# A change to a kernel

A Trainium2 kernel in Tile. Each change is traced through the code before it is run; then its result is given, and at the end why.

## The inputs

From the reference program:

~~~python
D_MODEL = 1024
BATCH = 1
SEQ = 256
DEPTH = 2
CHUNK = 64
N_A = DEPTH // 2
N_B = DEPTH - N_A
RET_HEADS = 4
RET_QK_DIM = D_MODEL // RET_HEADS
RET_V_DIM = 2 * D_MODEL // RET_HEADS
ROPE_BASE = 10000.0
FOX_HEADS = 16
FOX_HEAD_DIM = D_MODEL // FOX_HEADS
Q_BLOCK = 128
FORGET_BIAS = 3.0
D_FF = 2816
N_EXPERTS = 8
TOP_K = 2
D_FF_EXPERT = 3584
N_DENSE = (DEPTH + 1) // 2
N_MOE = DEPTH // 2
EPS = 1e-6
kernel_name = "yoco_retention_fox_moe_trunk"
_drawn_inputs = setup_inputs
def setup_inputs(seed: int = 0) -> dict:
    key = jax.random.key(seed)
    ks = jax.random.split(key, 32)
    D = D_MODEL
    f32 = jnp.float32
    def nrm(k, shape):
        return jax.random.normal(k, shape, f32)
    def w(k, shape, fan_in, scale=1.0):
        return nrm(k, shape) * (scale * fan_in ** -0.5)
    return {
        "x": nrm(ks[0], (BATCH, SEQ, D)),
        "c": nrm(ks[1], (BATCH, D)),
        "ada_w": w(ks[2], (DEPTH, D, 6 * D), D, 0.5),
        "ada_b": 0.02 * nrm(ks[3], (DEPTH, 6 * D)),
        "norm_g": 1.0 + 0.01 * nrm(ks[4], (DEPTH, 2, D)),
        "ret_w_in": w(ks[5], (N_A, D, 6 * D), D),
        "ret_w_o": w(ks[6], (N_A, 2 * D, D), 2 * D),
        "kv_ada_w": w(ks[7], (D, 2 * D), D, 0.5),
        "kv_ada_b": 0.02 * nrm(ks[8], (2 * D,)),
        "kv_norm_g": 1.0 + 0.01 * nrm(ks[9], (D,)),
        "fox_w_kv": w(ks[10], (D, 2 * D), D),
        "fox_w_f": w(ks[11], (D, FOX_HEADS), D),
        "fox_b_f": FORGET_BIAS + 0.1 * nrm(ks[12], (FOX_HEADS,)),
        "fox_w_qg": w(ks[13], (N_B, D, 2 * D), D),
        "fox_w_o": w(ks[14], (N_B, D, D), D),
        "ffn_w_gate": w(ks[15], (N_DENSE, D, D_FF), D),
        "ffn_w_up": w(ks[16], (N_DENSE, D, D_FF), D),
        "ffn_w_down": w(ks[17], (N_DENSE, D_FF, D), D_FF),
        "router_w": w(ks[18], (N_MOE, D, N_EXPERTS), D),
        "router_b": 0.01 * nrm(ks[19], (N_MOE, N_EXPERTS)),
        "moe_w_gate": w(ks[20], (N_MOE, N_EXPERTS, D, D_FF_EXPERT), D),
        "moe_w_up": w(ks[21], (N_MOE, N_EXPERTS, D, D_FF_EXPERT), D),
        "moe_w_down": w(ks[22], (N_MOE, N_EXPERTS, D_FF_EXPERT, D), D_FF_EXPERT),
        "final_ada_w": w(ks[23], (D, 2 * D), D, 0.5),
        "final_ada_b": 0.02 * nrm(ks[24], (2 * D,)),
        "final_norm_g": 1.0 + 0.01 * nrm(ks[25], (D,)),
    }
def setup_inputs(seed=0):
    import zlib
    import numpy as np
    out = dict(_drawn_inputs(seed))
    spreads = {}
    factors = {'norm_g': 4.051,
     'kv_ada_b': 7.619,
     'kv_norm_g': 8.0,
     'fox_w_f': 3.667,
     'fox_b_f': 8.0,
     'router_b': 4.41,
     'final_norm_g': 34.59,
     'final_ada_b': 2.995}
    for name, (base, spread) in spreads.items():
        noise = np.random.default_rng([zlib.crc32(name.encode()), seed]).standard_normal(out[name].shape)
        drawn = base * np.exp(spread * noise) if base else spread * noise
        out[name] = __import__('jax').numpy.asarray(drawn.astype(out[name].dtype))
    for name, factor in factors.items():
        out[name] = (out[name] * factor).astype(out[name].dtype)
    return out
~~~

## The kernel

This version passes the check below. Parts that the changes do not touch are left out, as marked.

~~~python
from contextlib import ExitStack
from functools import partial
import numpy as np
import concourse.bass as bass
import concourse.tile as tile
from concourse import mybir
from concourse._compat import with_exitstack
F32 = mybir.dt.float32
F32R = mybir.dt.float32r
I32 = mybir.dt.int32
AF = mybir.ActivationFunctionType
OP = mybir.AluOpType
AX = mybir.AxisListType
PSUM = bass.MemoryType.PSUM
D, S, KT, TT = 1024, 256, 8, 2
EPS = 1e-6
RH, CHUNK = 4, 64
FH = 16
DFF, NE, DFE = 2816, 8, 3584
NEG = -1e30
def constants():
    f = np.float32
    half = 128
# ... lines 24 to 41 left out
def trunk(ctx: ExitStack, tc: tile.TileContext, x, c, ada_w, ada_b, norm_g, ret_w_in, ret_w_o,
# ... lines 43 to 46 left out
    mm, vec, act = nc.tensor.matmul, nc.vector, nc.scalar
    def pool(name, bufs=1, **kw):
        return tc.tile_pool(name=name, bufs=bufs, reuse_waits="tile", **kw)
    keep = ctx.enter_context(pool("keep"))
    ps = ctx.enter_context(pool("ps", space=PSUM))
    wp = ctx.enter_context(pool("wp"))
    BANKS = {"mm": 4, "at": 4}
    def bank(shape, name="pm", tag="mm"):
        return ps.tile(shape, F32, tag=tag, bufs=BANKS[tag], name=name)
    def row_bcast(src, offset, n):
        return bass.AP(tensor=src.tensor, offset=src.offset + offset, ap=[[0, 128], [1, n]])
    def rearr(src, offset, pitch, kt, n):
        return bass.AP(tensor=src.tensor, offset=src.offset + offset,
                       ap=[[pitch, 128], [128 * pitch, kt], [1, n]])
    class Ring:
        def __init__(self, tag, dtype, n):
            self.tag, self.dtype, self.n = tag, dtype, 0
            self.base, self.more, self.phase = [(wp, n)], [], None
        def extend(self, p, n, phase):
            self.more, self.phase, self.n = [(p, n)], phase, 0
        def size(self, phase):
            return sum(k for _, k in self.slots(phase))
        def slots(self, phase):
            return (self.more if phase is not None and phase == self.phase else []) + self.base
        def tile(self, shape, phase=None):
            slots = self.slots(phase)
            i = self.n % sum(k for _, k in slots)
            self.n += 1
            for p, k in slots:
                if i < k:
                    return p.tile(shape, self.dtype, tag=self.tag, bufs=k, name=self.tag)
                i -= k
    NR, NW = 4, 6
    rawr, hir, lor = Ring("raw", F32, NR), Ring("whi", F32R, NW), Ring("wlo", F32R, NW)
    class Stream:
        def __init__(self):
            self.items, self.loaded, self.used, self.h = [], 0, 0, 0
            self.raws, self.made = {}, []
        def load(self, upto):
            while self.loaded < min(upto, len(self.items)):
                it = self.items[self.loaded]
                raw = rawr.tile(it["shape"], it.get("phase"))
                nc.sync.dma_start(raw, it["src"])
                self.raws[self.loaded] = raw
                self.loaded += 1
        def step(self, later):
# ... lines 93 to 109 left out
            else:
                hi = hir.tile(hs, it["phase"])
                act.copy(hi, part)
                lo = lor.tile(hs, it["phase"])
# ... lines 114 to 118 left out
        def done(self):
            del self.raws[self.used]
            self.used += 1
        def fill(self, spare=2, steps=3):
            later = []
            while self.used < len(self.items) and steps > 0:
                it = self.items[self.used]
                held = sum(lo is not None for _, lo in self.made)
                if "use" not in it and held >= hir.size(it["phase"]) - spare:
                    break
                self.step(later)
                steps -= 1
            return later
        def half(self, fill=True):
            while not self.made:
                self.start()
            w = self.made.pop(0)
            later = self.fill() if fill else []
            tick()
            for f in later:
                f()
            return w
        def start(self):
            later = []
            self.step(later)
            for f in later:
                f()
    stream = Stream()
    side, queue = [], []
    def tick():
        for g in side[::-1]:
            if next(g, "end") == "end":
                side.remove(g)
        if queue:
            g = queue.pop(0)
            if next(g, "end") != "end":
                side.append(g)
    def flush():
        while side or queue:
            tick()
    def split(hi, lo, src):
        act.copy(hi, src)
        vec.tensor_tensor(lo, src, hi.bitcast(F32), op=OP.subtract)
    p1 = ctx.enter_context(ExitStack())
    np1 = p1.enter_context(pool("np1"))
    rpool = lambda name, bufs=1: pool(name, bufs, side="right")
    order = ctx.enter_context(ExitStack())
    order.enter_context(tc.manual_schedule())
    xin_pool = ctx.enter_context(ExitStack())
    xp = xin_pool.enter_context(rpool("xp"))
    crow = xp.tile([8, 128], F32, name="crow")
    nc.sync.dma_start(crow, c.rearrange("b (k p) -> (b k) p", p=128))
    cm = keep.tile([128, 904], F32, name="cm")
    nc.sync.dma_start(cm[:, :256], misc[:, :256])
    ident, ones, tri, stri, iota = (cm[:, i * 128:(i + 1) * 128] for i in range(5))
    fmask, prio = cm[:, 640:896], cm[:, 896:904]
    xt = xp.tile([128, TT, D], F32, name="xt")
    nc.sync.dma_start(xt, x.rearrange("b (t p) d -> p (b t) d", p=128))
    invd = keep.tile([128, 1], F32, name="invd")
    vec.memset(invd, 1.0 / D)
    epsc = keep.tile([128, 1], F32, name="epsc")
    vec.memset(epsc, EPS)
    csil = keep.tile([128, KT], F32, name="csil")
    vcol = keep.tile([128, 152], F32, name="vcol")
    ng = lambda i: vcol[:, 112 + i * 8:120 + i * 8]
    kvg = vcol[:, 144:152]
    hT = np1.tile([128, KT, S], F32, name="hT")
    wf = keep.tile([128, KT, FH], F32, name="wf")
    bf = keep.tile([128, FH], F32, name="bf")
    rw = keep.tile([128, KT, NE], F32, name="rw")
    rb_ = keep.tile([NE, 1], F32, name="rb_")
    cols, rowp, early_rows = {}, [], []
    def ada_add(acc, raw, kt, kt0=0):
        if kt == kt0:
            vec.tensor_scalar(acc, raw[:, kt % 2, :], csil[:, kt:kt + 1], None, op0=OP.mult)
        else:
            vec.scalar_tensor_tensor(acc, raw[:, kt % 2, :], csil[:, kt:kt + 1], acc, op0=OP.mult, op1=OP.add)
    def ada_acc():
        return np1.tile([128, D], F32, tag="adaacc", bufs=4, name="adaacc")
    def ada_col(acc, key, bias):
        yield
        pc = bank([128, 8], name="pc", tag="at")
        for i in range(8):
            mm(pc[:, i:i + 1], acc[:, i * 128:(i + 1) * 128], ones[:, 0:1], start=True, stop=True)
        yield
        t = keep.tile([128, 8], F32, name=f"ada_{key}")
        vec.tensor_tensor(t, pc, bias, op=OP.add)
        cols[key] = t
    def ada_row(acc, key, off, plus, times):
        t = keep.tile([128, D], F32, name=key)
        off_t = rowp[0].tile([128, D], F32, tag="rowb", name="rowb")
# ... lines 210 to 212 left out
        for n in range(2):
            sl = slice(n * 512, (n + 1) * 512)
            pr = bank([128, 512], name="pr", tag="at")
            mm(pr, ones, acc[:, n * 512:(n + 1) * 512], start=True, stop=True)
            vec.scalar_tensor_tensor(t[:, sl], pr, plus, off_t[:, sl], op0=OP.add, op1=OP.add)
        if times is not None:
            g = rowp[0].tile([128, D], F32, tag="rowb", name="rowg")
# ... lines 220 to 225 left out
    ONPE, EARLY, MID = (0, 2), 5, 4
    def col_sum(m, block, v, start, stop):
        if start and m % 4 == 0:
            pcs.append(bank([128, 4], name="pc", tag="at"))
        mm(pcs[m // 4][:, m % 4:m % 4 + 1], block, v, start=start and m % 4 == 0, stop=stop, skip_group_check=True)
    def first_items(name):
        src, off, pitch, _ = ada_src(0, name)
        acc = first[name] = ada_acc()
        on_pe = ONPE if name == "sh1" else ()
        def use(raw, kt):
            if kt in on_pe:
                for m in range(8):
                    col_sum(m, raw[:, kt % 2, m * 128:(m + 1) * 128], csil[:, kt:kt + 1], kt == on_pe[0], False)
                return
            if name == "sc1" or kt < KT - 2:
                ada_add(acc, raw, kt, 1 if 0 in on_pe else 0)
                return
            sl = slice(kt % 2 * 512, kt % 2 * 512 + 512)
            for k in range(2):
                vec.scalar_tensor_tensor(acc[:, sl], raw[:, k, sl], csil[:, KT - 2 + k:KT - 1 + k], acc[:, sl],
                                         op0=OP.mult, op1=OP.add)
        return [dict(src=rearr(src, off + s * 256 * pitch, pitch, 2, D), shape=[128, 2, D],
                     use=lambda raw, k, s=s: use(raw, 2 * s + k)) for s in range(4)]
    ADA = ("sh1", "sc1", "g1", "sh2", "sc2", "g2")
    def ada_src(l, name):
        i = ADA.index(name)
        return ada_w, l * D * 6 * D + i * D, 6 * D, vcol[:, l * 48 + i * 8:l * 48 + i * 8 + 8]
    kept = []
    def gap():
        if kept:
            g = kept.pop(0)
            next(g)
            next(g)
            queue.insert(0, g)
    def ada_items(src, offset, pitch, finish, keep_back=False, rows=False):
        hold = {}
        def use(raw, kt):
# ... lines 263 to 265 left out
            if kt == KT - 1:
                def late():
                    yield
                    yield
                    yield from finish(hold["acc"])
                if rows and not rowp:
                    early_rows.append(finish(hold["acc"]))
                elif keep_back:
                    kept.append(finish(hold["acc"]))
                else:
                    side.append(late())
        return [dict(src=rearr(src, offset + s * 256 * pitch, pitch, 2, D), shape=[128, 2, D],
                     use=lambda raw, k, s=s: use(raw, 2 * s + k)) for s in range(4)]
    def ada_cols(l, name, keep_back=False):
        src, off, pitch, bias = ada_src(l, name)
        return ada_items(src, off, pitch, lambda acc: ada_col(acc, f"{name}_{l}", bias), keep_back)
    def kv_cols(i, key, keep_back=False):
        return ada_items(kv_ada_w, i * D, 2 * D,
                         lambda acc: ada_col(acc, key, vcol[:, 96 + i * 8:104 + i * 8]), keep_back)
    def rows(src, off, pitch, key, bias, plus, times):
        return ada_items(src, off, pitch, lambda acc: ada_row(acc, key, bias, plus, times), rows=True)
    def gain(key, g, name):
        t = keep.tile([128, KT], F32, name=name)
        vec.scalar_tensor_tensor(t, cols[key], 1.0, g, op0=OP.add, op1=OP.mult)
        return t
    K8, K4, K2 = ([128, KT, 256], "n"), ([128, 4, 512], "k"), ([128, 2, D], "n")
    def want(src, offset, pitch, kind, phase=None, native=False):
        shape, by = kind
        return [dict(src=rearr(src, offset, pitch, shape[1], shape[2]), shape=shape, by=by, phase=phase,
                     native=native)]
    def want4(src, offset, pitch, phase=None):
        return sum((want(src, offset + hf * 512 * pitch, pitch, K4, phase) for hf in range(2)), [])
    def mixed(weights, others, lo, hi):
        res, done = [], 0
        for i, w in enumerate(weights):
            res.append(w)
            upto = min(len(others), max(0, -(-len(others) * (i + 1 - lo) // max(1, hi - lo))))
            res += others[done:upto]
            done = max(done, upto)
        return res + others[done:]
    NJ, EJ = DFF // 256, DFE // 512
    PLAIN = ()
    MORE = (4, 1)
    SPREAD = (3, 74)
    KEEP = (False,)
# ... lines 311 to 329 left out
    for j in range(4):
        wx += want(fox_w_o, j * 256 * D, D, K2)
    stream.items += first_items("sc1") + first_items("sh1")
    stream.items.insert(7, wr.pop(0))
    stream.items += mixed(
        wr + wf_ + wx,
        ada_cols(0, "g1") + ada_cols(0, "sh2") + ada_cols(0, "sc2") + ada_cols(0, "g2", True)
# ... lines 337 to 342 left out
    for i in range(NE * EJ + 1):
        if i < NE * EJ:
            e, j = divmod(i, EJ)
            stream.items += want4(moe_w_gate, e * D * DFE + j * 512, DFE, "moe")
            stream.items += want4(moe_w_up, e * D * DFE + j * 512, DFE, "moe")
        if i:
            for hf in range(2):
                stream.items += want(moe_w_down, ((i - 1) * 512 + hf * 256) * D, D, K2, "moe",
                                     (i - 1) % EJ in PLAIN)
    def rsqrt(p, v, shape, name):
        iv = p.tile(shape, I32, name=name + "i", tag="rs_i", bufs=2)
        y = p.tile(shape, F32, name=name + "y", tag="rs_y", bufs=2)
        t = p.tile(shape, F32, name=name + "t", tag="rs_t", bufs=2)
        vec.tensor_scalar(iv, v.bitcast(I32), 1, None, op0=OP.logical_shift_right)
        vec.tensor_scalar(iv, iv, -1.0, 1597463007.0, op0=OP.mult, op1=OP.add)
        g = iv.bitcast(F32)
        for _ in range(3):
# ... lines 360 to 364 left out
    def newton(r, u, v):
        vec.reciprocal(r, v)
        vec.tensor_tensor(u, u, r, op=OP.mult)
        vec.tensor_tensor(u, u, r, op=OP.mult)
        vec.scalar_tensor_tensor(r, u, 1.5, r, op0=OP.add, op1=OP.mult)
    class Norm:
        def __init__(self, p):
            self.p, self.sq, self.n = p, [], 0
            self.st = bank([128, TT], name="st", tag="at")
            self.v = p.tile([128, TT], F32, name="nv")
            act.activation(self.v[:, 0:1], epsc, AF.Sqrt)
        def square(self, kt):
            sq = self.p.tile([128, S], F32, tag="mt", bufs=8, name="sq")
            act.activation(sq, hT[:, kt, :], AF.Square)
            self.sq.append(sq)
        def sum(self, upto=KT):
            while self.n < min(upto, len(self.sq)):
                for t in range(TT):
                    mm(self.st[:, t:t + 1], self.sq[self.n][:, t * 128:(t + 1) * 128], invd,
                       start=(self.n == 0 and t == 0), stop=(self.n == KT - 1), skip_group_check=True)
                self.n += 1
        def finish(self, fillers=(gap, gap)):
# ... lines 387 to 391 left out
            r = p.tile([128, TT], F32, name="nr")
            u = p.tile([128, TT], F32, name="nu")
            vec.tensor_scalar(u, self.st, EPS, -0.5, op0=OP.add, op1=OP.mult)
            newton(r, u, v)
            dg = p.tile([128, TT, 128], F32, name="dg")
            for t in range(TT):
                vec.tensor_scalar(dg[:, t, :], ident, r[:, t:t + 1], None, op0=OP.mult)
            self.rb = bank([128, S], name="rb", tag="at")
            mm(self.rb, ones, dg.rearrange("p t k -> p (t k)"), start=True, stop=True)
            fillers[1]()
        def modulate(self, g, sh, hi, lo=None):
            ts = []
            for kt in range(KT):
                t = self.p.tile([128, S], F32, tag="mt", bufs=8, name="mt")
                ts.append(t)
                vec.scalar_tensor_tensor(t, hT[:, kt, :], g[:, kt:kt + 1], self.rb, op0=OP.mult, op1=OP.mult)
            yield
            for kt, t in enumerate(ts):
                act.activation(hi[:, kt, :], t, AF.Identity, bias=sh[:, kt:kt + 1])
            if lo is not None:
                for kt, t in enumerate(ts):
                    vec.scalar_tensor_tensor(lo[:, kt, :], t, sh[:, kt:kt + 1], hi[:, kt, :].bitcast(F32),
                                             op0=OP.add, op1=OP.subtract)
                    yield
    def run(gen):
        for _ in gen:
            pass
    PASSES = ((0, 0), (1, 0), (0, 1))
    def proj_b(dst, xs, first=False):
        if first:
            w = [stream.half(), stream.half()]
            for i, (a, b) in enumerate(PASSES):
                for kt in range(KT):
                    for j in range(2):
                        mm(dst[:, j, :], w[j][a][:, kt, :], xs[b][:, kt, :], start=(kt + i + j == 0),
                           stop=(i == 2 and kt == KT - 1), skip_group_check=True)
            return
        for j in range(2):
            w = stream.half()
            for i, (a, b) in enumerate(PASSES):
                for kt in range(KT):
                    mm(dst[:, j, :], w[a][:, kt, :], xs[b][:, kt, :],
                       start=(kt == 0 and i == 0), stop=(kt == KT - 1 and i == 2))
    def proj_a(dsts, w, xs, kt0, nk, first, last):
        for t, dst in enumerate(dsts):
            for k in range(nk):
                for i, (a, b) in enumerate(PASSES):
                    mm(dst, xs[b][:, kt0 + k, t * 128:t * 128 + 128], w[a][:, k, :],
                       start=(first and k == 0 and i == 0), stop=(last and k == nk - 1 and i == 2))
    def proj_a4(dsts, xs):
        for i in range(4):
            proj_a(dsts, stream.half(), xs, i * 2, 2, i == 0, i == 3)
    def out_acc(acc, xs, nk, first, last, gcol=None, norm=None):
        for nt in range(KT):
            if nt % 4 == 0:
                w = stream.half(not last or nt == 0)
            for k in range(nk):
                for i, (a, b) in enumerate(PASSES):
                    mm(acc[nt // 2][:, nt % 2, :], w[a][:, k, nt % 4 * 128:nt % 4 * 128 + 128], xs[b][:, k, :],
                       start=(first and nt % 2 == 0 and k == 0 and i == 0),
                       stop=(last and k == nk - 1 and i == 2), skip_group_check=True)
            if last:
                if nt % 2:
                    for m in (nt - 1, nt):
                        vec.scalar_tensor_tensor(hT[:, m, :], acc[m // 2][:, m % 2, :], gcol[:, m:m + 1],
                                                 hT[:, m, :], op0=OP.mult, op1=OP.add)
                        norm.square(m)
                norm.sum(nt - 2)
    def accs():
        return [bank([128, 2, S], name=f"acc{i}") for i in range(4)]
    vrow = xp.tile([128, 2, 128], F32, name="vrow")
# ... lines 463 to 465 left out
    act.dma_start(vrow[96:112, 0, :], kv_ada_b.rearrange("(k p) -> k p", p=128))
    stream.load(NR)
    pv = bank([128, KT], tag="at")
    nc.tensor.transpose(pv, crow, ident[0:8, 0:8])
    act.activation(csil, pv, AF.Silu)
    norm = Norm(np1)
    for kt in range(0, KT, 2):
        px = bank([128, 2, S], name="px")
        for j in range(2):
            for t in range(TT):
                nc.tensor.transpose(px[:, j, t * 128:(t + 1) * 128],
                                    xt[:, t, (kt + j) * 128:(kt + j + 1) * 128], ident)
        act.copy(hT[:, kt:kt + 2, :], px)
        norm.square(kt)
        norm.square(kt + 1)
        norm.sum(kt)
    for _ in range(4):
        stream.start()
    norm.finish()
    pv = bank([128, 152], tag="at")
    nc.tensor.transpose(pv[:, 112:152], vrow[0:40, 1, :], ident[0:40, 0:40])
    nc.tensor.transpose(pv[:, 0:112], vrow[0:112, 0, :], ident[0:112, 0:112])
    act.copy(vcol, pv)
    for _ in range(EARLY):
        stream.start()
    g = ada_col(first["sc1"], "sc1_0", vcol[:, 8:16])
    next(g)
    next(g)
    for _ in range(MID):
        stream.start()
    run(g)
    xin_pool.close()
    with ExitStack() as st:
        rp = st.enter_context(rpool("rp"))
        ah = rp.tile([128, KT, S], F32R, name="ah")
        al = rp.tile([128, KT, S], F32R, name="al")
        sh = keep.tile([128, KT], F32, name="ada_sh1_0")
        shift = norm.modulate(gain("sc1_0", ng(0), "G00"), sh, ah, al)
        next(shift)
        for _ in range(10 - EARLY - MID):
            stream.start()
        los = []
        stream.step(los)
        stream.step(los)
        stream.start()
        stream.start()
        for m in range(8):
            col_sum(m, first["sh1"][:, m * 128:(m + 1) * 128], ones[:, 0:1], False, True)
        for n, pc in enumerate(pcs):
            vec.tensor_tensor(sh[:, n * 4:n * 4 + 4], pc, vcol[:, n * 4:n * 4 + 4], op=OP.add)
            los[n]()
        run(shift)
        rot = rp.tile([128, 2, S], F32, name="rot")
        act.dma_start(rot, rope)
        xs = (ah, al)
        zs = {}
        def rotary(name, first=False):
            pq = bank([128, 2, S], name="pq")
            proj_b(pq, xs, first)
            t1 = rp.tile([128, 2, S], F32, tag="rt1", name="rt1")
            t2 = rp.tile([128, 2, S], F32, tag="rt2", name="rt2")
            q = rp.tile([128, 2, S], F32, tag=name, bufs=2, name=name)
            vec.tensor_tensor(t1, pq, rot[:, None, 0, :].to_broadcast([128, 2, S]), op=OP.mult)
            vec.tensor_tensor(t2, pq, rot[:, None, 1, :].to_broadcast([128, 2, S]), op=OP.mult)
            vec.tensor_tensor(q[:, 0, :], t1[:, 0, :], t2[:, 1, :], op=OP.subtract)
            vec.tensor_tensor(q[:, 1, :], t1[:, 1, :], t2[:, 0, :], op=OP.add)
            return q
        def token_major(name, fn):
            dst = [bank([128, 512], name="pa") for _ in range(TT)]
            proj_a4(dst, xs)
            o = rp.tile([128, TT, 512], F32, tag=name, bufs=2, name=name)
            for t in range(TT):
                act.activation(o[:, t, :], dst[t], fn)
            return o
        def mix(h, q, k, v, sg, dec):
# ... lines 541 to 545 left out
            sd = rp.tile([128, 384], F32, tag="sd", bufs=1, name="sd")
# ... lines 547 to 550 left out
            mm(po[0], sd[:, 0:128], v[:, 0, :], start=True, stop=True)
            mm(po[1], sd[:, 128:256], v[:, 0, :], start=True, stop=False)
            mm(po[1], sd[:, 256:384], v[:, 1, :], start=False, stop=True)
            mv = rp.tile([128, TT, 2], F32, tag="mv", bufs=2, name="mv")
            for t in range(TT):
                bs = rp.tile([128, 6], F32, tag="bs", bufs=2, name="bs")
                vec.bn_stats(bs, po[t])
                vec.bn_aggr(mv[:, t, :], bs)
            var = rp.tile([128, TT], F32, tag="var", bufs=2, name="var")
# ... lines 560 to 568 left out
            zh = rp.tile([128, 4, S], F32R, tag="zh", bufs=3, name="zh")
            zl = rp.tile([128, 4, S], F32R, tag="zl", bufs=3, name="zl")
# ... lines 571 to 579 left out
        for h in range(RH):
# ... lines 581 to 586 left out
            dec = rp.tile([128, 384], F32, tag="dec", bufs=2, name="dec")
# ... lines 588 to 592 left out
        for h in range(RH):
            for kk in range(0, 4, 2):
                last = h == RH - 1 and kk == 2
                if last:
                    flush()
                    norm = Norm(np1)
                zh, zl = zs[h]
                out_acc(acc, (zh[:, kk:kk + 2, :], zl[:, kk:kk + 2, :]), 2, h == 0 and kk == 0, last,
                        cols.get("g1_0"), norm)
        norm.finish()
    with ExitStack() as st:
        fp = st.enter_context(rpool("fp"))
        mh = fp.tile([128, KT, S], F32R, name="mh")
        ml = fp.tile([128, KT, S], F32R, name="ml")
        run(norm.modulate(gain("sc2_0", ng(1), "G01"), cols["sh2_0"], mh, ml))
        xs = (mh, ml)
        acc = accs()
        hid = []
        for j in range(NJ + 1):
            if j < NJ:
                pg = bank([128, 2, S], name="pg", tag="at")
                proj_b(pg, xs, j == 0)
                hd = fp.tile([128, 2, S], F32, tag="hd", bufs=2, name="hd")
                act.activation(hd, pg, AF.Silu)
                pu = bank([128, 2, S], name="pu", tag="at")
                proj_b(pu, xs)
                vec.tensor_tensor(hd, pu, hd, op=OP.mult)
                hh = fp.tile([128, 2, S], F32R, tag="hh", bufs=2, name="hh")
                hl = fp.tile([128, 2, S], F32R, tag="hl", bufs=2, name="hl")
# ... lines 622 to 630 left out
    with ExitStack() as st:
        xp2 = st.enter_context(rpool("xp2"))
        kh = xp2.tile([128, KT, S], F32R, tag="kh", name="kh")
        kl = xp2.tile([128, KT, S], F32R, tag="kl", name="kl")
        qh = xp2.tile([128, KT, S], F32R, name="qh")
        ql = xp2.tile([128, KT, S], F32R, name="ql")
        rowp.append(xp2)
        side += early_rows
        Gk, Gq = gain("kvsc", kvg, "Gkv"), gain("sc1_1", ng(2), "G10")
        run(norm.modulate(Gk, cols["kvsh"], kh, kl))
        kv, xs = (kh, kl), (qh, ql)
        S3 = [128, TT, FH]
        Ft = xp2.tile(S3, F32, name="Ft")
        Fh = xp2.tile([FH, S], F32R, name="Fh")
        Fl = xp2.tile([FH, S], F32R, name="Fl")
        nsel = xp2.tile([FH, FH], F32R, name="nsel")
        wfh = xp2.tile([128, KT, FH], F32R, name="wfh")
        wfl = xp2.tile([128, KT, FH], F32R, name="wfl")
        def forget():
            pfT = bank([FH, S], name="pfT", tag="at")
            for i, (a, b) in enumerate(PASSES):
                for kt in range(KT):
                    mm(pfT, (wfh, wfl)[a][:, kt, :], kv[b][:, kt, :], start=(i == 0 and kt == 0),
                       stop=(i == 2 and kt == KT - 1))
            fT = xp2.tile([128, S], F32, tag="fz2", bufs=2, name="fT")[0:FH, :]
            act.copy(fT, pfT)
            yield
            yield
# ... lines 659 to 661 left out
            fz, fa, fe, fu, fl, fr = (xp2.tile(S3, F32, name=n) for n in ("fz", "fa", "fe", "fu", "fl", "fr"))
# ... lines 663 to 683 left out
            mm(pF[:, 0, :], tri, fz[:, 0, :], start=True, stop=True)
            mm(pF[:, 1, :], ones, fz[:, 0, :], start=True, stop=False)
            mm(pF[:, 1, :], tri, fz[:, 1, :], start=False, stop=True)
            vec.tensor_copy(Ft, pF)
            yield
# ... lines 689 to 694 left out
        def early():
            yield from norm.modulate(Gq, cols["sh1_1"], qh, ql)
        kT = xp2.tile([128, KT, S], F32, name="fkT")
        def keys(j):
            pk = bank([128, 2, S], name="pk")
            proj_b(pk, kv, j == 0)
            act.copy(kT[:, 2 * j:2 * j + 2, :], pk)
        def queries(j):
            pk = bank([128, 2, S], name="pk")
            proj_b(pk, xs)
            q = xp2.tile([128, 2, S], F32, tag="fqT", bufs=2, name="fqT")
            act.activation(q, pk, AF.Copy, scale=0.125)
            return q
        def inverse(sg):
            yield
            for n in range(4):
                part = sg[:, n * 128:(n + 1) * 128]
                vec.tensor_scalar(part, part, 1.0, None, op0=OP.add)
                vec.reciprocal(part, part)
                yield
        def out_gates(j):
            pk = bank([128, 2, S], name="pk")
            proj_b(pk, xs)
            sg = xp2.tile([128, 2, S], F32, tag="fsg", bufs=2, name="fsg")
            act.activation(sg, pk, AF.Exp, scale=-1.0)
            sgs[j] = sg
            side.append(inverse(sg.rearrange("p k n -> p (k n)")))
        def values(n):
            dst = [bank([128, 512], name="pv2") for _ in range(TT)]
            proj_a4(dst, kv)
            for t in range(TT):
                act.copy(vv[:, t, n * 512:(n + 1) * 512], dst[t])
        sgs, os_ = {}, {}
        def head(h, q):
            j, i, b0 = h // 4, h % 4 // 2, h % 2 * 64
            kt = h // 2
            yield
            sel = nsel[:, h:h + 1].to_broadcast([FH, 128])
            pS = bank([128, 384], name="pS", tag="at")
            for sl, nk in ((slice(0, 128), 128), (slice(128, 384), 256)):
                qs = q[b0:b0 + 64, i, 0:128] if nk == 128 else q[b0:b0 + 64, i, 128:256]
                mm(pS[:, sl], sel, Fh[:, 0:nk], start=True, stop=False)
                mm(pS[:, sl], sel, Fl[:, 0:nk], start=False, stop=False)
                mm(pS[:, sl], qs, kT[b0:b0 + 64, kt, 0:nk], start=False, stop=True)
            dm = xp2.tile([128, 384], F32, tag="dm", bufs=4, name="dm")
            vec.scalar_tensor_tensor(dm[:, 0:128], pS[:, 0:128], Ft[:, 0, h:h + 1], fmask[:, 128:256],
# ... lines 741 to 743 left out
            mx = xp2.tile([128, 2], F32, tag="mx", bufs=4, name="mx")
            vec.tensor_reduce(mx[:, 0:1], dm[:, 0:128], axis=AX.X, op=OP.max, negate=True)
            vec.tensor_reduce(mx[:, 1:2], dm[:, 128:384], axis=AX.X, op=OP.max, negate=True)
            sm = xp2.tile([128, 2], F32, tag="sm", bufs=4, name="sm")
# ... lines 748 to 757 left out
            pts = xp2.tile([128, 384], F32, tag="pts", bufs=2, name="pts")
            act.copy(pts, pT)
            yield
            if h % 2 == 0:
                os_[h // 2] = bank([128, S], name="oT", tag="at")
            oT = os_[h // 2]
            vs = slice(h * 64, h * 64 + 64)
            mm(oT[b0:b0 + 64, :], vv[:, 0, vs], pts[:, 0:256], start=True, stop=False, skip_group_check=True)
            mm(oT[b0:b0 + 64, 128:256], vv[:, 1, vs], pts[:, 256:384], start=False, stop=True,
               skip_group_check=True)
            if h % 2:
                z = xp2.tile([128, S], F32, tag="fz2", bufs=2, name="fz2")
                vec.tensor_tensor(z, oT, sgs[j][:, i, :], op=OP.mult)
                act.copy(fzh[:, h // 2, :], z)
                yield
                vec.tensor_tensor(fzl[:, h // 2, :], z, fzh[:, h // 2, :].bitcast(F32), op=OP.subtract)
            yield
        side.append(early())
        keys(0)
        split(wfh, wfl, wf)
        keys(1)
        keys(2)
        side.append(forget())
        keys(3)
        vv = xp2.tile([128, TT, D], F32, name="vv")
        values(0)
        values(1)
        fzh = xp2.tile([128, KT, S], F32R, tag="kh", name="fzh")
        fzl = xp2.tile([128, KT, S], F32R, tag="kl", name="fzl")
# ... lines 787 to 794 left out
                norm = Norm(np1)
            out_acc(acc, (fzh[:, 2 * j:2 * j + 2, :], fzl[:, 2 * j:2 * j + 2, :]), 2, j == 0, j == 3,
                    cols.get("g1_1"), norm)
    mo = ctx.enter_context(rpool("mo"))
    wp2 = ctx.enter_context(rpool("wp2"))
    rawr.extend(wp2, MORE[0], "moe")
    mth = mo.tile([128, TT, D], F32R, name="mth")
    mtl = mo.tile([128, TT, D], F32R, name="mtl")
    htok = mo.tile([128, TT, D], F32, name="htok")
    gates = mo.tile([128, TT, NE], F32, name="gates")
    posm = mo.tile([128, TT, NE], F32, name="posm")
    flag = mo.tile([128, 1], I32, name="flag")
    stream.load(stream.used + rawr.size("moe"))
    with ExitStack() as st:
        rt = st.enter_context(rpool("rt"))
        phts = []
        def turn_h(t):
            for n in range(2):
                pm = bank([128, 4, 128], name="pht")
                for k in range(4):
                    nc.tensor.transpose(pm[:, k, :], hT[:, n * 4 + k, t * 128:(t + 1) * 128], ident)
                phts.append((htok[:, t, n * 512:(n + 1) * 512], pm.rearrange("p k n -> p (k n)")))
        norm.finish([partial(turn_h, 0), partial(turn_h, 1)])
        for dst, src in phts[:2]:
            act.copy(dst, src)
        m32 = rt.tile([128, KT, S], F32, name="m32")
        run(norm.modulate(gain("sc2_1", ng(3), "G11"), cols["sh2_1"], m32))
        for dst, src in phts[2:]:
            act.copy(dst, src)
        pl = bank([NE, S], name="pl", tag="at")
        for kt in range(KT):
            mm(pl, rw[:, kt, :], m32[:, kt, :], start=(kt == 0), stop=(kt == KT - 1))
        lgT = rt.tile([NE, S], F32, name="lgT")
        act.activation(lgT, pl, AF.Identity, bias=rb_)
        for f in stream.fill(0, 1):
            f()
        pms = []
        for t in range(TT):
            for n in range(2):
                pm = bank([128, 4, 128], name="pmt")
                for k in range(4):
                    nc.tensor.transpose(pm[:, k, :], m32[:, n * 4 + k, t * 128:(t + 1) * 128], ident)
                pm = pm.rearrange("p k n -> p (k n)")
                sl = slice(n * 512, (n + 1) * 512)
                act.copy(mth[:, t, sl], pm)
                pms.append((mtl[:, t, sl], pm, mth[:, t, sl].bitcast(F32)))
        sh3 = [128, TT, NE]
        b8 = lambda a: a[:, :, None].to_broadcast(sh3)
        lg = bank(sh3, name="lg", tag="at")
        for t in range(TT):
            nc.tensor.transpose(lg[:, t, :], lgT[:, t * 128:(t + 1) * 128], ident[0:NE, 0:NE])
        prb = prio[:, None, :].to_broadcast(sh3)
        def top(src, name):
            m = mo.tile([128, TT], F32, name=name + "m")
            vec.tensor_reduce(m, src, axis=AX.X, op=OP.max)
            eq = rt.tile(sh3, F32, name=name + "e")
            vec.tensor_tensor(eq, src, b8(m), op=OP.is_equal)
            vec.tensor_tensor(eq, eq, prb, op=OP.mult)
            pm_ = rt.tile([128, TT], F32, name=name + "p")
            vec.tensor_reduce(pm_, eq, axis=AX.X, op=OP.max)
            oh = mo.tile(sh3, F32, name=name + "o")
            vec.tensor_tensor(oh, eq, b8(pm_), op=OP.is_equal)
            return m, oh
        m1, oh1 = top(lg, "t1")
        lg2 = rt.tile(sh3, F32, name="lg2")
        vec.scalar_tensor_tensor(lg2, oh1, -3e38, lg, op0=OP.mult, op1=OP.add)
        m2, oh2 = top(lg2, "t2")
        sel = rt.tile(sh3, F32, name="sel")
        vec.tensor_tensor(sel, oh1, oh2, op=OP.add)
        for o, pm, hi in pms:
            vec.tensor_tensor(o, pm, hi, op=OP.subtract)
        pc = bank([128, 3, NE], name="pcum", tag="at")
        mm(pc[:, 0, :], stri, sel[:, 0, :], start=True, stop=True)
        mm(pc[:, 1, :], ones, sel[:, 0, :], start=True, stop=False)
        mm(pc[:, 1, :], stri, sel[:, 1, :], start=False, stop=True)
        mm(pc[:, 2, :], ones, sel[:, 0, :], start=True, stop=False)
        mm(pc[:, 2, :], ones, sel[:, 1, :], start=False, stop=True)
        vec.scalar_tensor_tensor(posm, pc[:, 0:2, :], 1.0, sel, op0=OP.add, op1=OP.mult)
        vec.tensor_scalar(posm, posm, -1.0, None, op0=OP.add)
        P0 = mo.tile([128, TT, 128], F32R, name="P0")
        for t in range(TT):
            vec.tensor_scalar(P0[:, t, :], iota, posm[:, t, 0:1], None, op0=OP.is_equal)
        for f in stream.fill(0, 4):
            f()
        cmax = rt.tile([128, 1], F32, name="cmax")
        vec.tensor_reduce(cmax, pc[:, 2, :], axis=AX.X, op=OP.max)
        vec.tensor_scalar(cmax, cmax, 128.0, None, op0=OP.is_gt)
        vec.tensor_copy(flag, cmax)
    def weigh():
        e2, g1 = (mo.tile([128, TT], F32, name=n) for n in ("e2", "g1"))
        vec.tensor_tensor(e2, m2, m1, op=OP.subtract)
        yield
        act.activation(e2, e2, AF.Exp)
        yield
        vec.tensor_scalar(g1, e2, 1.0, None, op0=OP.add)
        vec.reciprocal(g1, g1)
        vec.tensor_tensor(e2, e2, g1, op=OP.mult)
        t8 = mo.tile(sh3, F32, name="t8")
        vec.tensor_tensor(t8, oh2, b8(e2), op=OP.mult)
        vec.tensor_tensor(gates, oh1, b8(g1), op=OP.mult)
        vec.tensor_tensor(gates, gates, t8, op=OP.add)
# ... lines 896 to 898 left out
    with ExitStack() as st:
# ... lines 900 to 904 left out
        gh = ep.tile([128, TT, NE], F32R, name="gh")
        gl = ep.tile([128, TT, NE], F32R, name="gl")
        idr = ep.tile([128, 128], F32R, name="idr")
        act.copy(idr, ident)
        ex = {}
        def gather(e, P=None):
            if P is None:
                P = ep.tile([128, TT, 128], F32R, tag="P", bufs=1, name="P")
                for t in range(TT):
                    vec.tensor_scalar(P[:, t, :], iota, posm[:, t, e:e + 1], None, op0=OP.is_equal)
                yield
            xe = [ep.tile([128, KT, 128], F32R, tag=nm, bufs=2, name=nm) for nm in ("xeh", "xel")]
            ex[e] = d = {"x": xe}
            for i, (src, dst) in enumerate(zip((mth, mtl), xe)):
                for n in range(2):
                    px = bank([128, 4, 128], name="pxe", tag="at")
                    for k in range(4):
                        kt = n * 4 + k
                        for t in range(TT):
                            mm(px[:, k, :], src[:, t, kt * 128:(kt + 1) * 128], P[:, t, :],
                               start=(t == 0), stop=(t == 1))
                    act.copy(dst[:, n * 4:n * 4 + 4, :], px)
                    yield
            if e == 0:
                yield from weigh()
                split(gh, gl, gates)
                yield
            pPT = bank([128, S], name="pPT", tag="at")
            for t in range(TT):
                mm(pPT[:, t * 128:(t + 1) * 128], P[:, t, :], idr, start=True, stop=True)
            d["PT"] = ep.tile([128, S], F32R, tag="PT", bufs=2, name="PT")
            act.copy(d["PT"], pPT)
            yield
            pg = bank([128, 2, NE], name="pgs", tag="at")
            i = 0
            for t in range(TT):
                for g in (gh, gl):
                    mm(pg[:, 0, :], P[:, t, :], g[:, t, :], start=(i == 0), stop=(i == 3))
                    i += 1
            d["gs"] = ep.tile([128, 1], F32, tag="gs", bufs=2, name="gs")
            vec.tensor_copy(d["gs"], pg[:, 0, e:e + 1])
            yield
        def turn(e, j, hd, res):
# ... lines 948 to 951 left out
            if j in PLAIN:
                h32 = ep.tile([128, 4, 128], F32, tag="eh32", bufs=1, name="eh32")
                act.copy(h32, pT)
                res.append(h32)
            else:
                hh = ep.tile([128, 4, 128], F32R, tag="ehh", bufs=2, name="ehh")
                hl = ep.tile([128, 4, 128], F32R, tag="ehl", bufs=2, name="ehl")
# ... lines 959 to 961 left out
        def down(e, j, res):
            if j == 0:
                yd[:] = [bank([128, 512], name="yd", tag="at") for _ in range(2)]
            for hf in range(2):
                for n in range(2):
                    w = stream.half()
                    first, last = j == 0 and hf == 0, j == EJ - 1 and hf == 1
                    if j in PLAIN:
                        for k in range(2):
                            mm(yd[n], res[0][:, hf * 2 + k, :], w[0][:, k, :], start=False, stop=last and k == 1)
                    else:
                        proj_a([yd[n]], w, res, hf * 2, 2, first, last)
            if j < EJ - 1:
                return
            yh = ep.tile([128, D], F32R, tag="yh", name="yh")
            yl = ep.tile([128, D], F32R, tag="yl", name="yl")
            ys = []
            for n in range(2):
                y = ep.tile([128, 512], F32, tag="y", bufs=2, name="y")
                vec.scalar_tensor_tensor(y, yd[n], ex[e]["gs"], g2row[:, n * 512:(n + 1) * 512],
                                         op0=OP.mult, op1=OP.mult)
                ys.append(y)
            for n, y in enumerate(ys):
                split(yh[:, n * 512:(n + 1) * 512], yl[:, n * 512:(n + 1) * 512], y)
            side.append(scatter(ex[e]["PT"], yh, yl))
        def scatter(PT, yh, yl):
            for n in range(2):
                sl = slice(n * 512, (n + 1) * 512)
                for t in range(TT):
                    yield
                    pz = bank([128, 512], name="psc", tag="at")
                    mm(pz, PT[:, t * 128:(t + 1) * 128], yh[:, sl], start=True, stop=False)
                    mm(pz, PT[:, t * 128:(t + 1) * 128], yl[:, sl], start=False, stop=True)
                    vec.tensor_tensor(htok[:, t, sl], htok[:, t, sl], pz, op=OP.add)
        g0 = gather(0, P0)
        for _ in range(4):
            next(g0)
        side.append(g0)
        todo = None
        for e in range(NE):
            for j in range(EJ):
                if j == EJ - 2 and e < NE - 1:
                    side.append(gather(e + 1))
                pgu = []
                for _ in range(2):
                    pd = bank([128, 512], name="pgu")
                    proj_a4([pd], ex[e]["x"])
                    pgu.append(pd)
                    if len(pgu) == 1:
                        hd = ep.tile([128, 512], F32, tag="ehd", bufs=2, name="ehd")
                        act.activation(hd, pd, AF.Silu)
                vec.tensor_tensor(hd, pgu[1], hd, op=OP.mult)
                if todo:
                    down(*todo)
                todo = (e, j, [])
                side.append(turn(e, j, hd, todo[2]))
        flush()
        down(*todo)
        flush()
    order.close()
    rv = nc.values_load(flag[0:1, 0:1], min_val=0, max_val=1)
    with tc.If(rv > 0):
        overflow(tc, pool, bank, rearr, ident, iota, posm, gates, mth, mtl, htok, g2row, pick,
                 moe_w_gate, moe_w_up, moe_w_down)
    with ExitStack() as st:
        fn = st.enter_context(pool("fn"))
        ss, v, r, u = (fn.tile([128, TT], F32, name=n) for n in ("fss", "fv", "fr", "fu"))
        act.activation(v[:, 0:1], epsc, AF.Sqrt)
        os = []
        for t in range(TT):
            sq = fn.tile([128, D], F32, tag="fsq", bufs=2, name="fsq")
            act.activation(sq, htok[:, t, :], AF.Square, accum_out=ss[:, t:t + 1])
            o = fn.tile([128, D], F32, tag="fo", bufs=2, name="fo")
# ... lines 1035 to 1038 left out
        newton(r, u, v)
        for t, o in enumerate(os):
            for n in range(2):
                sl = slice(n * 512, (n + 1) * 512)
# ... lines 1043 to 1045 left out
def overflow(tc, pool, bank, rearr, ident, iota, posm, gates, mth, mtl, htok, g2row, pick,
             moe_w_gate, moe_w_up, moe_w_down):
    nc = tc.nc
    mm, vec, act = nc.tensor.matmul, nc.vector, nc.scalar
    with ExitStack() as st:
        op = st.enter_context(pool("ov"))
        wv = st.enter_context(pool("ovw", bufs=2))
        with tc.For_i(0, NE, 1) as e:
            pk = op.tile([128, NE], F32, name="o_pk")
            nc.sync.dma_start(pk, pick[bass.ds(e, 1), :, :].rearrange("o p e -> p (o e)"))
            pe = op.tile([128, TT], F32, name="o_pe")
            ge = op.tile([128, TT], F32, name="o_ge")
            sc = op.tile([128, TT, NE], F32, name="o_sc")
            for src, dst in ((posm, pe), (gates, ge)):
                vec.tensor_tensor(sc, src, pk[:, None, :].to_broadcast([128, TT, NE]), op=OP.mult)
                vec.tensor_reduce(dst, sc, axis=AX.X, op=OP.add)
            vec.tensor_scalar(pe, pe, -128.0, None, op0=OP.add)
            P = op.tile([128, TT, 128], F32, name="o_P")
# ... lines 1064 to 1068 left out
            gs = op.tile([128, 1], F32, name="o_gs")
            vec.tensor_copy(gs, pg[:, 0:1])
            PT = op.tile([128, S], F32, name="o_PT")
# ... lines 1072 to 1075 left out
            xe = op.tile([128, KT, 128], F32, name="o_xe")
# ... lines 1077 to 1087 left out
            y = op.tile([128, D], F32, name="o_y")
            vec.memset(y, 0.0)
            for j in range(DFE // 512):
                pgu = []
                for w_ in (moe_w_gate, moe_w_up):
                    pd = bank([128, 512], name="o_pd")
                    for hf in range(2):
                        w = wv.tile([128, 4, 512], F32, tag="w", name="o_w")
# ... lines 1096 to 1098 left out
                        for k in range(4):
                            mm(pd, xe[:, hf * 4 + k, :], w[:, k, :], start=(hf == 0 and k == 0),
                               stop=(hf == 1 and k == 3))
                    pgu.append(pd)
                sg = op.tile([128, 512], F32, name="o_sg")
                act.activation(sg, pgu[0], AF.Silu)
# ... lines 1105 to 1108 left out
                hT = op.tile([128, 4, 128], F32, name="o_hT")
                vec.tensor_copy(hT, pT)
                w = wv.tile([128, 4, D], F32, tag="wd", bufs=1, name="o_wd")
                nc.sync.dma_start(w, moe_w_down[0, bass.ds(e, 1), j * 512:(j + 1) * 512, :]
                                  .rearrange("o (k p) n -> p (o k) n", p=128))
                for n in range(2):
                    sl = slice(n * 512, (n + 1) * 512)
                    pd = bank([128, 512], name="o_py")
                    for k in range(4):
                        mm(pd, hT[:, k, :], w[:, k, sl], start=(k == 0), stop=(k == 3))
                    vec.tensor_tensor(y[:, sl], y[:, sl], pd, op=OP.add)
            vec.scalar_tensor_tensor(y, y, gs, g2row, op0=OP.mult, op1=OP.mult)
            for n in range(2):
# ... lines 1122 to 1126 left out
_INS = ["x", "c", "ada_w", "ada_b", "norm_g", "ret_w_in", "ret_w_o", "kv_ada_w", "kv_ada_b",
# ... lines 1128 to 1130 left out
def kernel(**inputs):
    import concourse.bacc as _bacc
    import concourse.tile as _tile
    from concourse.bass_utils import run_bass_kernel_spmd as _run
    nc = _bacc.Bacc("TRN2", target_bir_lowering=False, num_devices=1)
    data = {n: inputs[n] for n in _INS}
    data.update(constants())
    arrays, args = {}, []
    for name, a in data.items():
        a = np.ascontiguousarray(a)
        arrays[f"in_{name}_dram"] = a
        args.append(nc.dram_tensor(f"in_{name}_dram", a.shape, mybir.dt.from_np(a.dtype),
                                   kind="ExternalInput").ap())
    args.append(nc.dram_tensor("out_0_dram", (1, S, D), F32, kind="ExternalOutput").ap())
# ... lines 1145 to 1149 left out
~~~

## The check

Each version is built for the chip and then run in the instruction-level simulator with its race detector on. The run must end, and the outputs must be finite and agree with the reference within bounds. A version can fail by a data race, a semaphore race, a deadlock, NaN or inf, wrong values, a read of memory that it has not written, or a refusal by the build. The simulator fills memory that was never written with NaN and refuses most reads of bytes that still belong to an earlier tile. Tile gives a tile its slot at its first write; tiles of one tag take their slots in the order in which the code first writes them, while other ready work may be reordered; a deadlock over slots is found when the kernel is built.

## Change 1, to the kernel above

~~~diff
--- before.py
+++ after.py
@@ -438,7 +438,18 @@
                 for i, (a, b) in enumerate(PASSES):
                     mm(dst, xs[b][:, kt0 + k, t * 128:t * 128 + 128], w[a][:, k, :],
                        start=(first and k == 0 and i == 0), stop=(last and k == nk - 1 and i == 2))
-    def proj_a4(dsts, xs):
+    def proj_a4(dsts, xs, between=None):
+        if between:
+            ws = [stream.half(False) for _ in range(4)]
+            for b, passes in enumerate(((0, 1), (0,))):
+                for i, w in enumerate(ws):
+                    for k in range(2):
+                        for a in passes:
+                            mm(dsts[0], xs[b][:, i * 2 + k, :], w[a][:, k, :], start=(i + k + a + b == 0),
+                               stop=(b == 1 and i == 3 and k == 1))
+                if b == 0:
+                    between()
+            return
         for i in range(4):
             proj_a(dsts, stream.half(), xs, i * 2, 2, i == 0, i == 3)
     def out_acc(acc, xs, nk, first, last, gcol=None, norm=None):
@@ -807,6 +818,9 @@
     stream.load(stream.used + rawr.size("moe"))
     with ExitStack() as st:
         rt = st.enter_context(rpool("rt"))
+        strir, onesr = (rt.tile([128, 128], F32R, name=n) for n in ("strir", "onesr"))
+        act.copy(strir, stri)
+        act.copy(onesr, ones)
         phts = []
         def turn_h(t):
             for n in range(2):
@@ -826,8 +840,6 @@
             mm(pl, rw[:, kt, :], m32[:, kt, :], start=(kt == 0), stop=(kt == KT - 1))
         lgT = rt.tile([NE, S], F32, name="lgT")
         act.activation(lgT, pl, AF.Identity, bias=rb_)
-        for f in stream.fill(0, 1):
-            f()
         pms = []
         for t in range(TT):
             for n in range(2):
@@ -859,17 +871,17 @@
         lg2 = rt.tile(sh3, F32, name="lg2")
         vec.scalar_tensor_tensor(lg2, oh1, -3e38, lg, op0=OP.mult, op1=OP.add)
         m2, oh2 = top(lg2, "t2")
-        sel = rt.tile(sh3, F32, name="sel")
+        sel = rt.tile(sh3, F32R, name="sel")
         vec.tensor_tensor(sel, oh1, oh2, op=OP.add)
         for o, pm, hi in pms:
             vec.tensor_tensor(o, pm, hi, op=OP.subtract)
         pc = bank([128, 3, NE], name="pcum", tag="at")
-        mm(pc[:, 0, :], stri, sel[:, 0, :], start=True, stop=True)
-        mm(pc[:, 1, :], ones, sel[:, 0, :], start=True, stop=False)
-        mm(pc[:, 1, :], stri, sel[:, 1, :], start=False, stop=True)
-        mm(pc[:, 2, :], ones, sel[:, 0, :], start=True, stop=False)
-        mm(pc[:, 2, :], ones, sel[:, 1, :], start=False, stop=True)
-        vec.scalar_tensor_tensor(posm, pc[:, 0:2, :], 1.0, sel, op0=OP.add, op1=OP.mult)
+        mm(pc[:, 0, :], strir, sel[:, 0, :], start=True, stop=True)
+        mm(pc[:, 1, :], onesr, sel[:, 0, :], start=True, stop=False)
+        mm(pc[:, 1, :], strir, sel[:, 1, :], start=False, stop=True)
+        mm(pc[:, 2, :], onesr, sel[:, 0, :], start=True, stop=False)
+        mm(pc[:, 2, :], onesr, sel[:, 1, :], start=False, stop=True)
+        vec.scalar_tensor_tensor(posm, pc[:, 0:2, :], 1.0, sel.bitcast(F32), op0=OP.add, op1=OP.mult)
         vec.tensor_scalar(posm, posm, -1.0, None, op0=OP.add)
         P0 = mo.tile([128, TT, 128], F32R, name="P0")
         for t in range(TT):
@@ -994,9 +1006,12 @@
                     mm(pz, PT[:, t * 128:(t + 1) * 128], yl[:, sl], start=False, stop=True)
                     vec.tensor_tensor(htok[:, t, sl], htok[:, t, sl], pz, op=OP.add)
         g0 = gather(0, P0)
-        for _ in range(4):
+        next(g0)
+        next(g0)
+        def between():
             next(g0)
-        side.append(g0)
+            next(g0)
+            side.append(g0)
         todo = None
         for e in range(NE):
             for j in range(EJ):
@@ -1005,7 +1020,8 @@
                 pgu = []
                 for _ in range(2):
                     pd = bank([128, 512], name="pgu")
-                    proj_a4([pd], ex[e]["x"])
+                    proj_a4([pd], ex[e]["x"], between)
+                    between = None
                     pgu.append(pd)
                     if len(pgu) == 1:
                         hd = ep.tile([128, 512], F32, tag="ehd", bufs=2, name="ehd")
~~~

### Trace

1. The hunks, in order.
 - `proj_a4` gains `between`. That branch pops four weight halves first, then runs passes (0,0) and (1,0) over all of them, calls `between()`, and runs pass (0,1). It touches the "mm" bank and the whi/wlo slots.
 - Two new `rt` tiles, `strir` and `onesr`, each [128,128] F32R, filled by `act.copy`.
 - `stream.fill(0, 1)` after `lgT` is removed.
 - `sel` becomes F32R. Five matmuls into `pc` use F32R operands, and `posm` reads `sel.bitcast(F32)`.
 - `g0` advances two steps before the loop; the next two steps and `side.append(g0)` move into `between`.
 - The first `proj_a4` call of the expert loop gets `between`, and later calls get None.

2. Does `xeh` exist before the first pass reads it? `gather(0, P0)` skips the `if P is None` block, so it has no opening yield. The first `next` sets `ex[0]`, writes `dst[:, 0:4, :]` of `xeh` and yields. The second writes `xeh[:, 4:8, :]`. The pass with b = 0 reads `xs[0][:, i * 2 + k, :]` for i 0..3 and k 0..1, which is indices 0..7, all written.

3. Does `xel` exist before b = 1? `between()` does two more `next(g0)` calls, i=1 n=0 and i=1 n=1, writing `xel[:, 0:4]` and `xel[:, 4:8]`. They are traced before any matmul with `xs[1]`. Python holds `xs` as a list of tiles, so reading the name earlier reads no bytes. Program order and Tile's dependencies close this.

4. Are the products complete? The old PASSES are (0,0), (1,0), (0,1). The new loop gives b=0 with a=0 and 1, then b=1 with a=0: the same 24 matmuls in another order. The weight index is `w[a][:, k, :]` and the stationary slice is [128,128], equal to the old `t * 128:t * 128 + 128` at t = 0.

5. Start and stop flags. `i + k + a + b == 0` holds once, at the first matmul. `stop` holds at b=1, i=3, k=1, the last one. In between, the gather matmuls go to `px`, tag "at", while `pd` is tag "mm". Per the Trainium skill's PSUM page, a start clears bits over its own 2 KiB bank only. Two live tiles do not share a bank, so the open group in `pd` keeps its partial sum.

6. Can holding four halves at once starve the ring? NW is 6. `fill(0, 4)` stops when held reaches `hir.size`, so at most six are prepared after it. `half(False)` pops and does not fill. It calls `start()` only when `made` is empty. With M halves made and M at least 4, no new tile is written while four are held. With M = 2, two starts occur and four tiles are live, fewer than 6. With M = 0, four starts occur and again four are live. No first write waits on a matmul that is traced after it. The extension reset `self.n = 0`, if used, only places tiles in another order; the live count stays below the slots.

7. Next trip: the up projection calls `proj_a4` with None. Its first `half()` pops and may fill up to three steps. Of the slots these need, those in `wp` belong to the four gate halves, whose last readers are at the latest the b=1 matmuls, already issued. This closes too.

8. Are the lo halves written? `start()` runs its `later` list at once, and `fill(0, 4)` results are run by `for f in ...: f()`. So every popped half has its wlo traced before use. Part of `step` is left out and is not guessed at.

9. The ticks. Four `tick()` calls now pass before `g0` joins `side`. `g0` is not executing when `between` calls `next`, because no generator encloses that call. It still has weigh, the gates split, PT and gs left, roughly six to eight yields. `gs` and `PT` are first read at j = EJ-1 = 6 of expert 0. Each j brings eight halves of ticks or thereabouts, so they are traced well before. The next `gather(1)` starts at j = 5, long after `g0` ends.

10. The name `between`: a def inside `trunk`, then `between = None` after the first call. The second projection of e=0 j=0 and all later ones take the old path. No closure reads it afterwards.

11. The removed `fill(0, 1)`. It carried no wait of its own for other code; it only prepared weights. One fewer prepared half is made up by `fill(0, 4)` or by `start()`. Item order in the stream is unchanged.

12. New F32R operands. `stri` and `ones` hold 0/1 and `sel` holds 0/1, presumably exact under rounding to F32R; the constants are partly left out. Products are 0 or 1 and sums are at most 256, exact in fp32 PSUM. Both operands of each of the five matmuls are F32R, with N = 8, as in `mm(pg[:, 0, :], P[:, t, :], g[:, t, :])`. `sel` is produced by `vec.tensor_tensor` directly into F32R, like `lo` in `split`; `posm` reads the bitcast form with the same element size. P0 gets `sel`'s values through `posm`.

13. Could `act.copy(strir, stri)` read too early? `stri` is `cm[:, 384:512]`. The load of `cm` beyond column 256 is not printed, but `forget` reads `iota`'s neighbours such as `fmask` (640:896) long before. The load that covers 384:512 is in an omitted line; nothing shown places it after this copy.

14. Space: `rt` grows by 2 × 512 B plus nothing for `sel`. The total cannot be formed from the printed lines (some of the calls that make `keep` tiles are omitted). A rough sum is near 200 KiB of about 208, so 1 KiB probably fits, with some residual risk.

15. Lifetimes: `strir` and `onesr` are last read by the `pc` matmuls inside the `with`, so nothing reads them after `rt` closes. ScalarE reads and writes SBUF here, and TensorE reads SBUF into PSUM: all legal.

16. Weighing. No fault found. The riskiest new access is the pass over `xs[1]`, closed by the two `next(g0)` calls in `between`. Next comes the hold of four halves, closed by six slots and `half(False)`. Remaining doubt is the SBUF total and the unseen parts of `step`. The forecast is a pass.

Verdict before the run: it passes the check (chance of passing: 89 in 100).

### Result

The version passed the check.

## Why change 1 passed

A near version deadlocked:

~~~text
DeadlockException: Deadlock detected!
Tile whi_6711 (needed by I-6712, InstTensorCopy from kernel.py::112) is waiting for a slot of tag 'whi' (without tag= or offset=, a tile's tag is its name) of pool 'wp' (bufs=6); all of that tag's slots are held by whi_6314, whi_6354, whi_6393, whi_6652, whi_6657, whi_6660.
Tile raw_6715 (needed by I-6716, InstDMACopy from kernel.py::89) is waiting for a slot of tag 'raw' (without tag= or offset=, a tile's tag is its name) of pool 'wp' (bufs=4); all of that tag's slots are held by raw_6312, raw_6391, raw_6655, raw_6705.
If the tiles on a line above must be live at the same time, raise bufs= for their tag or give some of them another tag.
[cut]
~~~

From that version to this one:

~~~diff
--- before.py
+++ after.py
@@ -441,5 +441,5 @@
     def proj_a4(dsts, xs, between=None):
         if between:
-            ws = [stream.half() for _ in range(4)]
+            ws = [stream.half(False) for _ in range(4)]
             for b, passes in enumerate(((0, 1), (0,))):
                 for i, w in enumerate(ws):
~~~

The change pops four weight halves and keeps all four until the `b == 1` pass. The weak place is therefore the `whi` ring. `ws = [stream.half(False) for _ in range(4)]` keeps it safe. With `False`, `half` skips `fill`, and `start` runs only while `made` is empty, so the four held halves need no seventh slot.

The near version called `stream.half()`. Its `fill` compares only the halves in `made` with `hir.size(it["phase"]) - spare`. The popped ones are not counted. With seven slots in this phase (six in `wp` and one from the ring's extension) it may keep five more prepared beside four popped, nine in all.

The message matches: `whi_6711` waits while six `whi` tiles hold all of `bufs=6` in `wp`. The likely cycle is this. The waiting copy on ScalarE stands in order ahead of the gather's `act.copy(dst[:, n * 4:n * 4 + 4, :], px)` for `xel`. The second pass needs `xel`, and only that pass releases the `whi` tiles of the popped halves. The `raw` line is likely a consequence, since the raw tiles are emptied by conversions queued behind the blocked copy.

`xel` itself is written by the two `next(g0)` calls in `between` before `xs[1]` is read.

On a chip. No chip run of this version is shown, and a pass in the simulator leaves that open.

The trace in hindsight. Step 6 decided it: four popped halves, no fill, no new `whi` tile while they are held.

- Step 9 says "Each j brings eight halves of ticks or thereabouts". The first trip has 8; later trips have 12, because `down` pops four more. Its "roughly six to eight yields" leans on left-out lines: five are printed after the fourth `next(g0)`, two in `weigh` and three in `gather`.
- Step 13 says "`forget` reads `iota`'s neighbours such as `fmask`". The printed read of `fmask` is in `head`.

Steps 8 and 13 rested partly on left-out lines, step 12 on presumed constants, and step 14's "near 200 KiB" was a guess. The pass settles space, the build's acceptance of the F32R operands, and the loading of `stri` for this build and simulator.

To carry over. When a change holds several popped ring tiles across a later pass, count popped plus prepared tiles against the slots, and check whether the prefetch limit counts the popped ones.
